# A change to a kernel

A Trainium2 kernel in Tile. Each change is traced through the code before it is run; then its result is given, and at the end why.

## The inputs

From the reference program:

~~~python
D_MODEL = 2048
BATCH = 1
SEQ = 256
DEPTH = 1
N_META = 16
BLOCK = 128
PAD = BLOCK - N_META
EPS = 1e-6
MASK_VALUE = -1e30
FOX_HEADS = 8
FOX_HEAD_DIM = D_MODEL // 16
FOX_WIDTH = FOX_HEADS * FOX_HEAD_DIM
GLA_HEADS = 4
GLA_KEY_WIDTH = D_MODEL // 2
GLA_VAL_WIDTH = D_MODEL
GLA_DK = GLA_KEY_WIDTH // GLA_HEADS
GLA_DV = GLA_VAL_WIDTH // GLA_HEADS
GLA_RANK = 16
GLA_TAU = 16.0
GLA_CHUNK = 64
D_FF = 4 * D_MODEL
SPLITS = (FOX_WIDTH, FOX_WIDTH, FOX_WIDTH, FOX_HEADS,
          GLA_KEY_WIDTH, GLA_KEY_WIDTH, GLA_VAL_WIDTH, GLA_VAL_WIDTH, GLA_RANK,
          D_MODEL, D_MODEL)
D_IN_PROJ = 3 * FOX_WIDTH + FOX_HEADS + 2 * GLA_KEY_WIDTH + 2 * GLA_VAL_WIDTH + GLA_RANK + 2 * D_MODEL
kernel_name = "fox_gla_gated_hybrid_block"
_drawn_inputs = setup_inputs
def setup_inputs(seed: int = 0) -> dict:
    key = jax.random.key(seed)
    ks = jax.random.split(key, 16)
    nrm = lambda k, shape, fan_in: jax.random.normal(k, shape, jnp.float32) * (fan_in ** -0.5)
    gain = lambda k, shape: 1.0 + 0.02 * jax.random.normal(k, shape, jnp.float32)
    return {
        "x": jax.random.normal(ks[0], (BATCH, SEQ, D_MODEL), jnp.float32),
        "meta_tokens": jax.random.normal(ks[1], (N_META, D_MODEL), jnp.float32),
        "norm_mix_g": gain(ks[2], (DEPTH, D_MODEL)),
        "w_in": nrm(ks[3], (DEPTH, D_MODEL, D_IN_PROJ), D_MODEL),
        "b_forget": jax.random.uniform(ks[4], (DEPTH, FOX_HEADS), jnp.float32, 1.0, 5.0),
        "w_alpha2": nrm(ks[5], (DEPTH, GLA_RANK, GLA_KEY_WIDTH), GLA_RANK),
        "b_alpha": 0.01 * jax.random.normal(ks[6], (DEPTH, GLA_KEY_WIDTH), jnp.float32),
        "gla_norm_g": gain(ks[7], (DEPTH, GLA_VAL_WIDTH)),
        "w_o_fox": nrm(ks[8], (DEPTH, FOX_WIDTH, D_MODEL), FOX_WIDTH),
        "w_o_gla": nrm(ks[9], (DEPTH, GLA_VAL_WIDTH, D_MODEL), GLA_VAL_WIDTH),
        "w_out": nrm(ks[10], (DEPTH, D_MODEL, D_MODEL), D_MODEL),
        "norm_mlp_g": gain(ks[11], (DEPTH, D_MODEL)),
        "w_ff1": nrm(ks[12], (DEPTH, D_MODEL, D_FF), D_MODEL),
        "w_ff2": nrm(ks[13], (DEPTH, D_FF, D_MODEL), D_FF),
        "final_norm_g": gain(ks[14], (D_MODEL,)),
    }
def setup_inputs(seed=0):
    import zlib
    import numpy as np
    out = dict(_drawn_inputs(seed))
    spreads = {}
    factors = {'norm_mix_g': 3.667,
     'b_alpha': 8.0,
     'gla_norm_g': 8.0,
     'norm_mlp_g': 11.643,
     'final_norm_g': 7.759}
    for name, (base, spread) in spreads.items():
        noise = np.random.default_rng([zlib.crc32(name.encode()), seed]).standard_normal(out[name].shape)
        drawn = base * np.exp(spread * noise) if base else spread * noise
        out[name] = __import__('jax').numpy.asarray(drawn.astype(out[name].dtype))
    for name, factor in factors.items():
        out[name] = (out[name] * factor).astype(out[name].dtype)
    return out
~~~

## The kernel

This version passes the check below. Parts that the changes do not touch are left out, as marked.

~~~python
from contextlib import ExitStack
import concourse.bass as bass
import concourse.tile as tile
from concourse import mybir
from concourse._compat import with_exitstack
F32 = mybir.dt.float32
F32R = mybir.dt.float32r
BF16 = mybir.dt.bfloat16
I32 = mybir.dt.int32
AF = mybir.ActivationFunctionType
ALU = mybir.AluOpType
AX = mybir.AxisListType
PSUM = bass.MemoryType.PSUM
P = 128
D = 2048
KT = D // P
NM = 16
NT = 256
NA = NM + NT
EPS = 1e-6
FOX_H, FOX_D = 8, 128
GLA_H, GLA_DK, GLA_DV = 4, 256, 512
C = 64
R = (NM + C - 1, NM + 3 * C - 1, 2 * P - 1)
G1, G2 = P - NM, 2 * P - NM
Q = NT + (NT - G1) + NM
STACK = ((0, 0, 0), (16, 0, 0), (64, 1, 0), (96, 0, 1))
D_FF = 8192
NG = 4
MASKED = -1e30
BIG = 3.0e38
RAW = 5
NL = 4
SQ = 32
O_FQ, O_FK, O_FV, O_FF = 0, 1024, 2048, 3072
O_GQ, O_GK, O_GV, O_GR = 3080, 4104, 5128, 7176
O_GA, O_GF, O_GG = 9224, 9240, 11288
def stream():
    s = []
    for h in range(GLA_H):
        gates = [("in", O_GR + 512 * h + 128 * i, 0) for i in range(4)]
        keys = [("in", O_GK + 256 * h + 128 * i, 0) for i in range(2)]
# ... lines 43 to 55 left out
    for g in range(NG):
        s += [("ff1", 2048 * g + 128 * j, 0) for j in range(KT)]
        s += [("ff2", 128 * j, 2048 * g) for j in range(KT)]
    return s
@with_exitstack
def trunk(ctx: ExitStack, tc: tile.TileContext, hT, w_small, w_all, consts, w_alpha2, out):
    nc = tc.nc
    serial = [0]
    def nm(s):
        serial[0] += 1
        return f"{s}_{serial[0]}"
    const = ctx.enter_context(tc.tile_pool(name="const", bufs=1))
    keep = ctx.enter_context(tc.tile_pool(name="keep", bufs=1))
    wp = ctx.enter_context(tc.tile_pool(name="wp", bufs=5))
    tmp = ctx.enter_context(tc.tile_pool(name="tmp", bufs=2))
    dram = ctx.enter_context(tc.tile_pool(name="dram", bufs=1, space=bass.MemoryType.DRAM))
    pg = ctx.enter_context(tc.tile_pool(name="pg", bufs=3, space=PSUM))
    px = ctx.enter_context(tc.tile_pool(name="px", bufs=5, space=PSUM))
    cum = ExitStack()
    lin = cum.enter_context(tc.tile_pool(name="lin", bufs=1))
    def bank(pool, s):
        return pool.tile([P, 512], F32, tag="bank", name=nm(s))
    pin = tc.keep_in_program_order
    waiting = []
    def later(n, fn):
        waiting.append([n, fn])
    def issued():
        for e in list(waiting):
            e[0] -= 1
            if e[0] <= 0:
                waiting.remove(e)
                e[1]()
    def flush():
        while waiting:
            issued()
    chunk = [0]
    HK = KT // 2
    def pair():
        return wp.tile([P, HK, 2, P], F32R, tag="wt", name=nm("wt"))
    def weight_half(c, i, hi=None):
        raw = wp.tile([P, HK * P], F32, tag="raw", name=nm("raw"), bufs=RAW)
        both = pair()
        lo = both[:, :, 1, :]
        if hi is None:
            hi = both[:, :, 0, :]
        def step(k0, n):
            k = slice(k0, k0 + n)
            cols = slice(k0 * P, (k0 + n) * P)
            nc.sync.dma_start(raw[:, cols], w_all[c][:, i * HK * P + cols.start : i * HK * P + cols.stop])
            r = raw.rearrange("p (k m) -> p k m", m=P)[:, k, :]
            nc.scalar.copy(hi[:, k, :], r)
            nc.vector.tensor_tensor(lo[:, k, :], r, hi[:, k, :].bitcast(F32), op=ALU.subtract)
        return hi, lo, step
    def next_weights(keep_hi=None):
        c = chunk[0]
        chunk[0] += 1
        parts = []
        for i in range(2):
            hi, lo, step = weight_half(c, i, None if keep_hi is None else keep_hi[:, HK * i : HK * (i + 1), :])
            step(0, HK)
            parts.append((hi, lo))
        return lambda k: (parts[k // HK][0][:, k % HK, :], parts[k // HK][1][:, k % HK, :])
    def mac2(ps, hi, lo, x, first, last):
        nc.tensor.matmul(ps, hi, x, start=first, stop=False)
        nc.tensor.matmul(ps[:, 0:NT], lo, x[:, 0, :], start=False, stop=last)
    def gemm2(w, x, k0=0, nk=KT):
        ps = bank(pg, "ps")
        for k in range(nk):
            hi, lo = w(k0 + k)
            mac2(ps, hi, lo, x[k], k == 0, k == nk - 1)
        issued()
        return ps
    def gemm_all(w, x, n=NA):
        ps = bank(pg, "psa")
        for k in range(KT):
            hi, lo = w(k)
            nc.tensor.matmul(ps[:, 0:n], hi, x[:, k, 0, :], start=(k == 0), stop=False)
            nc.tensor.matmul(ps[:, 0:n], lo, x[:, k, 0, :], start=False, stop=False)
            nc.tensor.matmul(ps[:, 0:n], hi, x[:, k, 1, :], start=False, stop=(k == KT - 1))
        issued()
        return ps
    evicted = [None]
    def total(ps, t=None):
        b = tmp.tile([P, NT], F32, tag="evb", name=nm("evb"))
        nc.scalar.copy(b, ps[:, NT:512])
        if t is None:
            t = tmp.tile([P, NT], F32, tag="evt", name=nm("evt"), bufs=4)
        evicted[0] = nc.vector.tensor_tensor(t, ps[:, 0:NT], b, op=ALU.add)
        return t
    def split_to(dst_hi, dst_lo, src):
        nc.scalar.copy(dst_hi, src)
        nc.vector.tensor_tensor(dst_lo, src, dst_hi.bitcast(F32), op=ALU.subtract)
    def split(pool, tag, src, bufs=None):
        kw = {} if bufs is None else {"bufs": bufs}
        hi = pool.tile(list(src.shape), F32R, tag=tag + "h", name=nm(tag + "h"), **kw)
        lo = pool.tile(list(src.shape), F32R, tag=tag + "l", name=nm(tag + "l"), **kw)
        split_to(hi, lo, src)
        return hi, lo
    def three(out, lhs, rhs, first, last):
        nc.tensor.matmul(out, lhs[0], rhs[0], start=first, stop=False)
        nc.tensor.matmul(out, lhs[0], rhs[1], start=False, stop=False)
        nc.tensor.matmul(out, lhs[1], rhs[0], start=False, stop=last)
    ones = const.tile([P, NA], F32, name="ones")
    nc.vector.memset(ones, 1.0)
    ones_r = const.tile([P, P], F32R, name="ones_r")
    nc.scalar.copy(ones_r, ones[:, 0:P])
    def root(sums, n, scale, room=None):
        if room is None:
            room = [tmp.tile([P, 3], F32, tag=t, name=nm(t))[:, 0:n] for t in ("rv", "ry", "ri", "rr")]
        v, y, i, r = room
        i = i.bitcast(I32)
        nc.vector.tensor_scalar(v, sums, scale, EPS, op0=ALU.mult, op1=ALU.add)
        nc.vector.tensor_scalar(i, v.bitcast(I32), 1, None, op0=ALU.logical_shift_right)
        nc.vector.tensor_scalar(y.bitcast(I32), i, -1.0, 1597463007.0, op0=ALU.mult, op1=ALU.add)
        for _ in range(3):
            nc.vector.tensor_tensor(r, y, y, op=ALU.mult)
            nc.vector.scalar_tensor_tensor(r, r, -0.5, v, op0=ALU.mult, op1=ALU.mult)
            nc.vector.scalar_tensor_tensor(y, r, 1.5, y, op0=ALU.add, op1=ALU.mult)
        return y
    def token_sums(ps, parts, tiles):
        for c, t in enumerate(tiles):
            for i, p in enumerate(parts):
                nc.tensor.matmul(ps[:, c : c + 1], p[:, t : t + P], ones[:, 0:1], start=(i == 0),
                                 stop=(i == len(parts) - 1))
    def spread(ps, y, tiles, n):
        d = tmp.tile([P, NA], F32, tag="diag", name=nm("diag"), bufs=1)[:, 0:n]
        done = 0
        for c, t in enumerate(tiles):
            nc.vector.tensor_scalar(d[:, done : t + P], ident[:, done - t :], y[:, c : c + 1], None,
                                    op0=ALU.mult)
            done = t + P
        nc.tensor.matmul(ps[:, 0:n], ones[:, 0:P], d, start=True, stop=True)
    def operand(pool, name, size, places, tag):
        t = pool.tile([P, size], F32R, tag=tag, name=nm(name))
        rows = []
        for at, gap in places:
            both = t[:, at : at + 2 * gap].rearrange("p (o t) -> p o t", t=gap) if at + 2 * gap <= size else None
            rows.append(both[:, :, 0:NT])
        return rows
    S1, S2 = 10264, 8244
    AT_S1 = [(40 + 512 * k, NT) for k in range(KT)]
    AT_S2 = [(16 + 512 * k, NT) for k in range(KT)]
    h = keep.tile([P, KT, NA + 3], F32, name="h")
    x = keep.tile([P, S1], F32R, tag="s1", name="x")
    x = x[:, 24 : 24 + 640 * KT].rearrange("p (k o t) -> p k o t", o=2, t=320)[:, :, :, 0:NA]
    xt = [x[:, k, :, NM:NA] for k in range(KT)]
    cons = const.tile([P, 426], F32, name="cons")
    eps = cons[:, 425:426]
    nc.vector.memset(eps, EPS)
    ident, scan = cons[:, 0:P], cons[:, P : P + NA]
    ggn, ba, bf = cons[:, 400:416], cons[:, 416:424], cons[:, 424:425]
    room = keep.tile([P, KT * 2 * NT], F32, tag="s2", name="room")
    at_room = [0]
    def take(*shape):
        n = 1
        for d in shape:
            n *= d
        ap = room[:, at_room[0] : at_room[0] + n]
        at_room[0] += n
        if len(shape) == 2:
            ap = ap.rearrange("p (a b) -> p a b", b=shape[1])
        return ap
    wsm = take(KT, 40)
    wa2 = take(1024)
    nc.gpsimd.memset(wa2, 0.0)
    def gain(i, k):
        return h[:, k, NA + i : NA + i + 1]
    NF = 7
    warm = bank(px, "warm")
# ... lines 225 to 232 left out
    def first_weights(c0, n, k0):
        raw = wp.tile([P, HK * P], F32, tag="raw", name=nm("raw"), bufs=RAW)
        both = pair()[:, 0 : 2 * n].rearrange("p (c k) o m -> p c k o m", k=2)
        hi, lo = both[:, :, :, 0, :], both[:, :, :, 1, :]
        r = raw[:, 0 : 2 * n * P].rearrange("p (c k m) -> p c k m", k=2, m=P)
        def load(k, nk):
            rows = w_all[c0 : c0 + n, :, (k0 + k) * P : (k0 + k + nk) * P]
            pin(nc.sync.dma_start(r[:, :, k : k + nk, :], rows.rearrange("c p (k m) -> p c k m", m=P)))
        def cut(k, nk, at):
            ks = slice(k, k + nk)
            at(nc.scalar.copy(hi[:, :, ks, :], r[:, :, ks, :]))
            at(nc.vector.tensor_tensor(lo[:, :, ks, :], r[:, :, ks, :], hi[:, :, ks, :].bitcast(F32),
                                       op=ALU.subtract))
        return hi, lo, load, cut
    def load_h(eng, k0, n):
        pin(eng.dma_start(h[:, k0 : k0 + n, :], hT[:, k0 : k0 + n, :]))
    def square(q):
        sq = acc if q == 0 else sqs[q % 2]
        pin(nc.scalar.activation(sq, h[:, 4 * q : 4 * q + 4, 0:NA], AF.Square))
        if q:
            nc.vector.tensor_tensor(acc, acc, sq, op=ALU.add)
    stages = {}
    def load_stage(s):
        stages[s] = [first_weights(c0, n, 2 * s) for c0, n in ((0, 4), (4, 3))]
        for k in range(2) if s < 2 else (0,):
            if s == 1:
                load_h(nc.sync, 2 + k, 1)
            for hi, lo, load, cut in stages[s]:
                load(k, 1 if s < 2 else 2)
            if s == k == 0:
                load_h(nc.sync, 1, 1)
# ... lines 264 to 270 left out
    for s in range(KT // 2):
# ... lines 272 to 275 left out
        for kk in range(2):
            k = 2 * s + kk
            at = pin if s < 2 else lambda ins: ins
            if k == 0:
                at(nc.vector.tensor_scalar(x[:, k, 0, :], h[:, k, 0:NA], gain(0, k), None, op0=ALU.mult))
            else:
                at(nc.scalar.activation(x[:, k, 0, :], h[:, k, 0:NA], AF.Identity, scale=gain(0, k)))
            at(nc.vector.scalar_tensor_tensor(x[:, k, 1, :], h[:, k, 0:NA], gain(0, k),
                                              x[:, k, 0, :].bitcast(F32), op0=ALU.mult, op1=ALU.subtract))
            for hi, lo, load, cut in (wa, wb):
                if s < 2:
                    cut(kk, 1, at)
                elif kk == 0:
                    cut(0, 2, at)
            at = [(w[0][:, c, kk, :], w[1][:, c, kk, :]) for w, n in ((wa, 4), (wb, 3)) for c in range(n)]
            st, sp = k == 0, k == KT - 1
            for c, (hi, lo) in enumerate(at):
                ps = first_ps[c]
                if c < NF - 1:
                    nc.tensor.matmul(ps, hi, x[:, k, :, NM:NA], start=st, stop=False)
                else:
                    nc.tensor.matmul(ps[:, 0:NA], hi, x[:, k, 0, :], start=st, stop=False)
                    nc.tensor.matmul(ps[:, 0:NA], hi, x[:, k, 1, :], start=False, stop=False)
            for c, (hi, lo) in enumerate(at):
                ps = first_ps[c]
                if c < NF - 1:
                    nc.tensor.matmul(ps[:, 0:NT], lo, x[:, k, 0, NM:NA], start=False, stop=sp)
                else:
                    nc.tensor.matmul(ps[:, 0:NA], lo, x[:, k, 0, :], start=False, stop=sp)
        if s % 2:
            square(s // 2)
# ... lines 307 to 309 left out
    for at, _, _ in STACK:
# ... lines 311 to 314 left out
    for i in range(2):
        both = pair()
        w = both[:, :, 0, :]
        nc.gpsimd.memset(both.bitcast(F32), 0.0)
        ws = wsm[:, HK * i : HK * (i + 1), :]
        for at, n, src in ((0, 16, 0), (32, 8, 32), (64, 16, 0), (96, 16, 0)):
            nc.scalar.copy(w[:, :, at : at + n], ws[:, :, src : src + n])
        for at, n, src in ((16, 16, 0), (48, 8, 32)):
# ... lines 323 to 326 left out
    rb = keep.tile([P, NA], F32, tag="rb", name="rb")
    norm1 = {}
    def norm1_sums():
        norm1["ps"] = bank(px, "prb")
        token_sums(norm1["ps"][:, 300:], [acc[:, 0, :]], tiles3)
        norm1["y"] = root(norm1["ps"][:, 300:303], 3, 1.0 / D)
    def norm1_spread():
        spread(norm1["ps"], norm1["y"], tiles3, NA)
        nc.scalar.copy(rb, norm1["ps"][:, 0:NA])
    rbt = rb[:, NM:NA]
    fl, fb, fc = ga[32:40], fc[32:40], fc[32:40]
    stack = lin.tile([P, 1024], F32R, name="stack_w"), lin.tile([P, NA], F32R, name="stack_g")
    decay += [lin.tile([P, 2, Q + NA], F32, name=f"decay{i}") for i in range(2, GLA_H)]
    def stack_decays():
        w, g = stack
        nc.scalar.copy(w, wa2)
        nc.scalar.copy(g, ga)
        for at, lower_w, lower_g in STACK:
            rows = slice(at, at + 16)
            if lower_w:
                nc.vector.tensor_tensor(w[rows], wa2[rows], w[rows].bitcast(F32), op=ALU.subtract)
            if lower_g:
                nc.vector.tensor_tensor(g[rows], ga[rows], g[rows].bitcast(F32), op=ALU.subtract)
    def decays(hd):
# ... lines 351 to 354 left out
        for i in range(2):
# ... lines 356 to 360 left out
            nc.vector.tensor_scalar(zm[:, i, :], z, b, 0.0, op0=ALU.add, op1=ALU.min)
        nc.scalar.activation(za, za, AF.Exp, scale=-1.0)
        nc.scalar.activation(za, za, AF.Ln, bias=1.0)
        nc.vector.tensor_tensor(zm, zm, za, op=ALU.subtract)
        for i in range(2):
            nc.vector.tensor_tensor_scan(za[:, i, :], ones, zm[:, i, :], 0.0, op0=ALU.mult, op1=ALU.add)
        ref = tmp.tile([P, 2, 3], F32, tag="ref", name=nm("ref"))
        neg = tmp.tile([P, 2, 3], F32, tag="neg", name=nm("neg"))
        nc.vector.tensor_scalar(ref[:, :, 0:2], za[:, :, R[0] : R[1] + 1 : R[1] - R[0]], 1.0 / 16.0, None, op0=ALU.mult)
        nc.vector.tensor_scalar(ref[:, :, 2:3], za[:, :, R[2] : R[2] + 1], 1.0 / 16.0, None, op0=ALU.mult)
        nc.vector.tensor_scalar(neg, ref, -1.0, None, op0=ALU.mult)
        at = 0
        for n, g in ((NT, 0), (NT - G1, 1), (NM, 2)):
            for i in range(2):
                nc.scalar.activation(decay[hd][:, i, at : at + n], za[:, i, NA - n :], AF.Exp, scale=1.0 / 16.0,
                                     bias=neg[:, i, g : g + 1])
            at += n
        for g in range(3):
            t = slice(P * g, min(P * (g + 1), NA))
            for i in range(2):
                nc.scalar.activation(decay[hd][:, i, Q + t.start : Q + t.stop], za[:, i, t], AF.Exp, scale=-1.0 / 16.0,
                                     bias=ref[:, i, g : g + 1])
    fdram = dram.tile([1, FOX_H * NA], F32, name="fdram")
    def forget():
        fa, fm = room[32:40, 0:NA], room[32:40, NA : 2 * NA]
        nc.vector.tensor_tensor(fl, fl, fb, op=ALU.add)
        nc.scalar.activation(fa, fl, AF.Abs, bias=bf[32:40, :])
        nc.vector.tensor_scalar(fm, fl, bf[32:40, :], 0.0, op0=ALU.add, op1=ALU.min)
        nc.scalar.activation(fa, fa, AF.Exp, scale=-1.0)
        nc.scalar.activation(fa, fa, AF.Ln, bias=1.0)
        nc.vector.tensor_tensor(fm, fm, fa, op=ALU.subtract)
        nc.vector.tensor_tensor_scan(fc, ones[32:40, :], fm, 0.0, op0=ALU.mult, op1=ALU.subtract)
        nc.gpsimd.dma_start(fdram.rearrange("o (h t) -> (o h) t", t=NA), fc)
    og_box = []
    def og_tile():
        if not og_box:
            og_box.append(operand(keep, "og", S2, AT_S2, "s2"))
        return og_box[0]
    def gla_gates(ts):
        sg = att.tile([P, 4, NT], F32, tag="sg", name=nm("sg"))
        for i in range(4):
            t = ts[i] if ts else total(gemm2(next_weights(), xt))
            nc.vector.tensor_tensor(t, t, rbt, op=ALU.mult)
            nc.scalar.activation(sg[:, i, :], t, AF.Sigmoid)
            nc.vector.tensor_tensor(sg[:, i, :], sg[:, i, :], t, op=ALU.mult)
        return sg
    def padded(pool, name, cols, dtype=F32):
        t = pool.tile([P, cols], dtype, name=name)
        nc.gpsimd.memset(t if dtype == F32 else t.bitcast(F32), 0.0)
        return t
    at0 = lin.tile([P, NT], F32, name="at0")
    at2 = padded(lin, "at2", SQ, F32R)
    at2f = lin.tile([P, SQ], F32, name="at2f")
    v0 = [lin.tile([P, GLA_DV], F32R, name=n) for n in ("v0h", "v0l")]
# ... lines 415 to 417 left out
    for step, base, mult in ((-NM, 0, 1), (NM, 0, -1)):
# ... lines 419 to 421 left out
    def gla_head(hd, sg, ready=None):
        ki = att.tile([P, 2, NA], F32, tag="ki", name=nm("ki"))
        q0 = ready[0] if ready else att.tile([P, 2, NT], F32, tag="qd", name=nm("qd"))
        q1 = att.tile([P, 2, NT - G1], F32, tag="q1", name=nm("q1"))
        q2 = att.tile([P, 2, NM], F32, tag="q2", name=nm("q2"))
        k2 = att.tile([P, 2, 2, NM], F32, tag="k2", name=nm("k2"))
# ... lines 428 to 438 left out
        nc.vector.tensor_tensor(q0, q0, e[:, :, 0:NT], op=ALU.mult)
        st = {}
        at1 = att.tile([P, NT - G1], F32, tag="at1", name=nm("at1"))
        def scores():
# ... lines 443 to 449 left out
            nc.scalar.copy(at1, p1)
            f = at2f[0:SQ]
            nc.vector.tensor_tensor(f.rearrange("p (j q) -> p j q", q=NM), p2.unsqueeze(1).to_broadcast([SQ, 2, NM]),
                                    diag[0:SQ].rearrange("p (j q) -> p j q", q=NM), op=ALU.mult)
            nc.scalar.copy(at2[0:SQ], f)
            nc.vector.tensor_tensor(at2[SQ : 2 * SQ], f, at2[0:SQ].bitcast(F32), op=ALU.subtract)
            nc.scalar.copy(at2[2 * SQ : 3 * SQ], f)
            for ap, n, base in ((at0[:, 0:G1], G1, NM), (at1[:, 0:P], P, 0)):
                nc.gpsimd.affine_select(ap, ap, pattern=[[1, n]], compare_op=ALU.is_ge, fill=0.0, base=base,
                                        channel_multiplier=-1)
        v1 = att.tile([P, GLA_DV], F32, tag="v1", name=nm("v1"))
        vT = att.tile([P, 8, 4, SQ], F32, tag="vT", name=nm("vT"))
        vE = att.tile([P, 4 * NM], F32, tag="vE", name=nm("vE"))
        def move():
            rows = dram.tile([2 * P, 4 * P], F32, tag="rows", name=nm("rows"), bufs=2)
            ends = dram.tile([P, 4 * NM], F32, tag="ends", name=nm("ends"), bufs=2)
            nc.gpsimd.dma_start(rows.rearrange("(g p) e -> p g e", p=P), vT.rearrange("p (g j) c s -> p g (j c s)", j=4))
            nc.gpsimd.dma_start(ends, vE)
            moved = st["moved"] = att.tile([P, 2, 4, 4, SQ], F32, tag="oT", name=nm("moved"))
            src = rows.rearrange("(b d) (j e) -> j d b e", d=SQ, e=P)
            for j in range(4):
                nc.gpsimd.dma_start(moved[SQ * j : SQ * (j + 1)].rearrange("p g i c s -> p (g i) (c s)"), src[j])
            moved = st["last"] = att.tile([P, 2, 4, SQ], F32, tag="last", name=nm("last"))
            src = ends.rearrange("(b d) (j e) -> j d b e", d=SQ, e=SQ)
            for j in range(2):
                for q in range(3):
                    nc.gpsimd.dma_start(moved[SQ * q : SQ * (q + 1), j], src[j])
        def turn():
            turned = att.tile([P, GLA_DV + 2 * P], F32, tag="vT", name=nm("turned"))
            for g, dst in ((0, turned), (1, v1)):
                for c in range(4):
                    nc.vector.transpose(dst[:, P * c : P * (c + 1)], st["moved"][:, g, :, c, :])
            n, low = 3 * SQ, slice(2 * SQ, 3 * SQ)
            end = turned[:, GLA_DV:]
            nc.vector.transpose(end[0:n], st["last"][0:n].rearrange("p j i s -> p (j i s)"))
            nc.scalar.copy(v2[0:n], end[0:n])
            nc.vector.tensor_tensor(v2[low], end[low], v2[low].bitcast(F32), op=ALU.subtract)
            split_to(*v0, turned[:, 0:GLA_DV])
        later(5, scores)
        for i in range(4):
            ps = gemm_all(next_weights(), x)
            nc.vector.tensor_tensor(vT[:, :, i, :], ps[:, 0 : 2 * P].rearrange("p (j s) -> p j s", s=SQ),
                                    rb[:, 0 : 2 * P].rearrange("p (j s) -> p j s", s=SQ), op=ALU.mult)
            nc.vector.tensor_tensor(vE[:, NM * i : NM * (i + 1)], ps[:, 2 * P : NA], rb[:, 2 * P :], op=ALU.mult)
        move()
        def outputs():
            with tc.issue_after(evicted[0].ins):
                turn()
            oT = st["oT"] = att.tile([P, 4, NT], F32, tag="oT", name=nm("oT"))
            a0 = split(att, "a0", at0)
            so = st["so"] = take(4, NT) if hd == 0 else att.tile([P, 4, NT], F32, tag="vT", name=nm("so"))
            po = [bank(px, "po").rearrange("p (j t) -> p j t", t=NT) for _ in range(2)]
            for c in range(4):
                three(po[c // 2][:, c % 2, :], [e[:, P * c : P * (c + 1)] for e in v0], a0, c % 2 == 0, False)
            for i, pj in enumerate(po):
                nc.tensor.matmul(pj[:, :, G2:], v2[:, P * i : P * (i + 1)], at2, start=False, stop=False)
            for i, pj in enumerate(po):
                for j in range(2):
                    v = slice(P * (2 * i + j), P * (2 * i + j + 1))
                    nc.tensor.matmul(pj[:, j, G1:], v1[:, v], at1, start=False, stop=(j == 1))
                nc.scalar.copy(oT[:, 2 * i : 2 * i + 2, :], pj)
                nc.scalar.activation(so[:, 2 * i : 2 * i + 2, :], pj, AF.Square)
            nc.gpsimd.tensor_tensor(so[:, 0:2, :], so[:, 0:2, :], so[:, 2:4, :], op=ALU.add)
            nc.gpsimd.tensor_tensor(so[:, 0, :], so[:, 0, :], so[:, 1, :], op=ALU.add)
            if "sg" in st:
                gated()
            st["sq"] = split(att, "a0", so[:, 0, :])
        def sums():
            pr = bank(px, "pr")[:, 0:NT]
            for i in range(2):
                nc.tensor.matmul(pr, ones_r, st["sq"][i], start=(i == 0), stop=(i == 1))
            st["y"] = root(pr, NT, 1.0 / GLA_DV, [st["so"][:, i, :] for i in (1, 2, 3, 3)])
        def gated():
            nc.gpsimd.tensor_tensor(st["oT"], st["oT"], st["sg"], op=ALU.mult)
        def scale():
            oT = st["oT"]
            for i in range(4):
                j = 4 * hd + i
                nc.vector.scalar_tensor_tensor(oT[:, i, :], oT[:, i, :], ggn[:, j : j + 1], st["y"], op0=ALU.mult,
                                               op1=ALU.mult)
                split_to(og_tile()[j][:, 0, :], og_tile()[j][:, 1, :], oT[:, i, :])
        later(3, outputs)
        later(4, sums)
        if sg is None:
            st["sg"] = gla_gates(None)
            gated()
            scale()
        else:
            st["sg"] = sg
            later(7, scale)
    att = cum.enter_context(tc.tile_pool(name="att", bufs=1, reuse_waits="tile"))
    ts = [total(ps) for ps in first_ps[0:4]]
    qd0 = att.tile([P, 2, NT], F32, tag="qd", name=nm("qd"))
    for tag, n in (("ki", 2 * NA), ("q1", 2 * (NT - G1)), ("q2", 2 * NM), ("k2", 4 * NM), ("at1", NT - G1), ("v1", GLA_DV)):
        att.tile([P, n], F32, tag=tag, name=nm(tag))
    for i in range(2):
        total(first_ps[4 + i], qd0[:, i, :])
    norm1_sums()
    ps = bank(pg, "psa")
    for k in range(KT):
        for o in range(2):
            nc.tensor.matmul(ps[:, 0:NA], small[k // HK][:, k % HK, :], x[:, k, o, :], start=(k == o == 0),
                             stop=(k == KT - 1 and o == 1))
    issued()
    norm1_spread()
    nc.vector.tensor_tensor(ga, ps[:, 0:NA], rb, op=ALU.mult)
    nc.gpsimd.dma_start(fb, ga[48:56])
    sg0 = gla_gates(ts[0:4])
    table = nc.scalar.preload_act_table_set("natural_log_exp_and_others")
    tc.keep_in_program_order(table)
    def with_table(fn, *args):
        with tc.issue_after(table.ins):
            fn(*args)
    for hd in range(GLA_H):
        later(1 + 3 * hd, lambda hd=hd: with_table(decays, hd))
    later(3 * GLA_H - 1, lambda: with_table(forget))
    gla_head(0, sg0, (qd0, first_ps[NF - 1]))
    for hd in range(1, GLA_H):
        gla_head(hd, None)
    flush()
    og = og_tile()
    cum.close()
    late = ctx.enter_context(tc.tile_pool(name="late", bufs=1, reuse_waits="tile"))
    of = late.tile([P, FOX_H, 2, NT], F32R, name="of")
    oft = [of[:, k] for k in range(FOX_H)]
    fox = ExitStack()
    att = fox.enter_context(tc.tile_pool(name="fox", bufs=2, reuse_waits="tile"))
    BL = ((0, NM + P, 0), (1, NA, NM + P))
    vcs = [padded(late, f"vc{i}", P, F32R) for i in range(2)]
    pcs = [padded(late, f"pc{i}", NM, F32R) for i in range(2)]
    own = padded(late, "own", 1)
    for q in range(3):
        nc.gpsimd.memset(own[SQ * q : SQ * (q + 1)], 1.0)
        nc.gpsimd.memset(own[SQ * q : SQ * q + NM], 0.0)
    def forget_sums(hd):
        t = att.tile([P, NA], F32, tag="negc", name=nm("negc"))
        nc.gpsimd.dma_start(t, fdram[:, NA * hd : NA * (hd + 1)].to_broadcast([P, NA]))
        return t
    sums = [forget_sums(0)]
    def fox_head(hd):
        fk = att.tile([P, NA], F32, tag="fk", name=nm("fk"))
        fq = att.tile([P, NT], F32, tag="fq", name=nm("fq"), bufs=1)
# ... lines 592 to 596 left out
        pr_ = att.tile([P, 416], F32, tag="pr", name=nm("pr"))
        st = att.tile([P, 8], F32, tag="st", name=nm("st"))
        nc0 = att.tile([P, NM + P], F32, tag="nc0", name=nm("nc0"))
# ... lines 600 to 603 left out
        for dst, src in ((nc0[:, NM:], negc[:, NM : NM + P]), (negc[:, NM + P :],) * 2):
            nc.gpsimd.affine_select(dst, src, pattern=[[-1, P]], compare_op=ALU.is_ge, fill=MASKED, base=0,
                                    channel_multiplier=1)
        box = {}
        def wide_scores():
            box["pq"] = bank(px, "pq")
            three(box["pq"][:, BL[1][2] :][:, 0:NA], fqs, fks, True, True)
        def scores():
            pq = box["pq"]
            nc.tensor.matmul(pq[:, 0 : BL[0][1]], fq[:, 0:P], fk[:, 0 : BL[0][1]], start=True, stop=True)
            for b, n, at0 in BL:
                pp = pr_[:, at0 : at0 + n]
                nc.vector.tensor_tensor_reduce(pp, pq[:, at0 : at0 + n], nc0 if b == 0 else negc, -1.0, BIG,
                                               op0=ALU.add, op1=ALU.min, accum_out=st[:, b : b + 1])
                nc.scalar.activation(pp, pp, AF.Exp, scale=-1.0, bias=st[:, b : b + 1],
                                     accum_out=st[:, 2 + b : 3 + b])
            nc.vector.reciprocal(st[:, 4:6], st[:, 2:4])
            for b, n, at0 in BL:
                pp = pr_[:, at0 : at0 + n]
                nc.vector.tensor_scalar(pp, pp, st[:, 4 + b : 5 + b], None, op0=ALU.mult)
        vT = att.tile([P, NA], F32, tag="vT", name=nm("vT"))
        vc, pc = vcs[hd % 2], pcs[hd % 2]
        q1 = NM + P
        rows = dram.tile([5 * P, P], F32, tag="fox_rows", name=nm("rows"), bufs=2)
        ends = dram.tile([6 * SQ, SQ], F32, tag="fox_ends", name=nm("ends"), bufs=2)
        grid = rows.rearrange("(g p) e -> p g e", p=P)
        rest = ends.rearrange("(b d) e -> d b e", d=SQ)
        def move_v():
            nc.gpsimd.dma_start(grid[:, 0:2, :], vT[:, 0 : 2 * P].rearrange("p (g e) -> p g e", e=P))
            nc.gpsimd.dma_start(ends[0:P], vT[:, NA - SQ :])
        def move_p():
            nc.gpsimd.dma_start(grid[:, 2, :], pr_[:, 0:P])
            nc.gpsimd.dma_start(grid[:, 3:5, :], pr_[:, q1 : q1 + 2 * P].rearrange("p (g e) -> p g e", e=P))
            last = pr_[P - SQ :, P:].rearrange("p (b e) -> p b e", e=SQ)[:, 0:9:8, :]
            nc.gpsimd.dma_start(rest[:, 4:6, :], last)
            moved = box["moved"] = att.tile([P, 5, 4, SQ], F32, tag="moved", name=nm("moved"), bufs=1)
            src = rows.rearrange("(b d) (j e) -> j d b e", d=SQ, e=SQ)
            for j in range(4):
                nc.gpsimd.dma_start(moved[SQ * j : SQ * (j + 1)].rearrange("p g i s -> p (g i) s"), src[j])
            last = box["last"] = att.tile([P, 6, SQ], F32, tag="last", name=nm("last"), bufs=1)
            for j in range(3):
                nc.gpsimd.dma_start(last[SQ * j : SQ * (j + 1)], rest)
        def turn():
            moved, n = box["moved"], 3 * SQ
            last = box["last"][0:n].rearrange("p b e -> p (b e)")
            pT = box["pT"] = att.tile([P, NM + P], F32, tag="pT", name=nm("pT"))
            vb = box["vb"] = att.tile([P, P], F32, tag="vb", name=nm("vb"), bufs=1)
            nc.gpsimd.memset(pT[:, 0:NM], 0.0)
            for dst, g in ((vT[:, 0:P], 0), (vb, 1), (pr_[:, q1 : q1 + P], 2), (pr_[:, q1 + P : q1 + 2 * P], 3),
                           (pT[:, NM:], 4)):
                nc.vector.transpose(dst, moved[:, g].rearrange("p i s -> p (i s)"))
            v_end, p_end = vT[0:n, P : 2 * P], pr_[0:n, 0 : 2 * SQ]
            nc.vector.transpose(v_end, last[:, 0:P])
            nc.vector.transpose(p_end, last[:, P:])
            nc.vector.tensor_copy(pT[0:NM, 0:NM], p_end[0:NM, NM : 2 * NM])
            nc.scalar.copy(vc[0:n], v_end)
            nc.vector.tensor_tensor(vc[2 * SQ : n], v_end[2 * SQ :], vc[2 * SQ : n].bitcast(F32), op=ALU.subtract)
            p_end = p_end[:, 3 * NM :]
            nc.scalar.activation(pc[0:n], p_end, AF.Identity, scale=own[0:n])
            nc.vector.scalar_tensor_tensor(pc[SQ : 2 * SQ], p_end[SQ : 2 * SQ], own[SQ : 2 * SQ],
                                           pc[SQ : 2 * SQ].bitcast(F32), op0=ALU.mult, op1=ALU.subtract)
            box["va"] = split(att, "va", vT[:, 0:P], 1)
            box["pa"] = split(att, "pa", pr_[:, q1 : q1 + 2 * P], 1)
        def wide_out():
            box["po"] = bank(px, "pof")
            three(box["po"][:, 0:NT], box["va"], box["pa"], True, False)
            nc.tensor.matmul(box["po"][:, NT - NM : NT], vc, pc, start=False, stop=False)
        def out_v():
            po = box["po"]
            nc.tensor.matmul(po[:, P - NM : NT], box["vb"], box["pT"], start=False, stop=True)
            nc.scalar.copy(of[:, hd, 0, :], po[:, 0:NT])
            nc.vector.tensor_tensor(of[:, hd, 1, :], po[:, 0:NT], of[:, hd, 0, :].bitcast(F32),
                                    op=ALU.subtract)
        steps.append((wide_scores, scores, wide_out, out_v, turn))
        later(1, lambda: fox_slot(hd))
        ps = gemm_all(next_weights(), x)
        evicted[0] = nc.vector.tensor_tensor(vT, ps[:, 0:NA], rb, op=ALU.mult)
# ... lines 681 to 683 left out
    def fox_slot(n):
        for hd, i in ((n - 2, 2), (n, 0), (n - 2, 3), (n, 1)):
            if hd >= 0:
                steps[hd][i]()
        if n:
            later(2 if n < FOX_H - 1 else 1, lambda: fox_turn(n - 1))
    def fox_turn(hd):
        with tc.issue_after(evicted[0].ins):
            steps[hd][4]()
    for hd in range(FOX_H):
        fox_head(hd)
    def gate():
        t = total(gemm2(next_weights(), xt))
        nc.gpsimd.tensor_tensor(t, t, rbt, op=ALU.mult)
        s = late.tile([P, NT], F32, tag="gate", name=nm("gate"), bufs=6)
        nc.scalar.activation(s, t, AF.Sigmoid)
        return s
    def fox_out(hd):
        steps[hd][2]()
        steps[hd][3]()
    later(2, lambda: fox_out(FOX_H - 2))
    later(3, lambda: fox_turn(FOX_H - 1))
    later(4, lambda: fox_out(FOX_H - 1))
    ahead = [gate() for _ in range(4)]
    flush()
    fox.close()
    mix = ExitStack()
    yf = mix.enter_context(tc.tile_pool(name="mix", bufs=1, reuse_waits="tile")).tile([P, KT, NT], F32, name="yf")
# ... lines 712 to 722 left out
    for j in range(KT):
        split_to(y[j][:, 0, :], y[j][:, 1, :], yf[:, j, :])
    mix.close()
    gat = ctx.enter_context(tc.tile_pool(name="gat", bufs=2, reuse_waits="tile"))
    ht = h[:, :, NM:NA]
    x2 = operand(keep, "x2", S2, AT_S2, "s2")
    def square_sum(j, acc):
        if j == 0:
            nc.scalar.activation(acc, ht[:, j, :], AF.Square)
        else:
            sq = gat.tile([P, NT], F32, tag="hsq", name=nm("hsq"))
            nc.scalar.activation(sq, ht[:, j, :], AF.Square)
            nc.gpsimd.tensor_tensor(acc, acc, sq, op=ALU.add)
    def add_residual(j, ps):
        nc.vector.tensor_tensor(ht[:, j, :], ps[:, 0:NT], ht[:, j, :], op=ALU.add)
        nc.vector.tensor_tensor(ht[:, j, :], ps[:, NT:512], ht[:, j, :], op=ALU.add)
    def last_root(s):
        q = tmp.tile([P, 3], F32, tag="rq", name=nm("rq"))[:, 0:1]
        pin(nc.scalar.activation(q, s, AF.Sqrt, scale=1.0 / D, bias=eps))
        v = tmp.tile([P, 3], F32, tag="rv", name=nm("rv"))[:, 0:1]
        pin(nc.vector.tensor_scalar(v, s, -0.5 / D, -0.5 * EPS, op0=ALU.mult, op1=ALU.add))
        y = tmp.tile([P, 3], F32, tag="ry", name=nm("ry"))[:, 0:1]
        pin(nc.vector.reciprocal(y, q))
        r = tmp.tile([P, 3], F32, tag="rr", name=nm("rr"))[:, 0:1]
        pin(nc.vector.scalar_tensor_tensor(r, y, y, v, op0=ALU.mult, op1=ALU.mult))
        pin(nc.vector.scalar_tensor_tensor(y, r, 1.5, y, op0=ALU.add, op1=ALU.mult))
        return y
    acc2 = gat.tile([P, NT], F32, tag="acc", name="acc2", bufs=1)
    for j in range(KT):
        add_residual(j, gemm2(next_weights(), y))
        nc.scalar.activation(x2[j][:, 0, :], ht[:, j, :], AF.Identity, scale=gain(1, j))
        nc.vector.scalar_tensor_tensor(x2[j][:, 1, :], ht[:, j, :], gain(1, j),
                                       x2[j][:, 0, :].bitcast(F32), op0=ALU.mult, op1=ALU.subtract)
        square_sum(j, acc2)
    r2b = keep.tile([P, NT], F32, tag="rb", name="r2b")
    box = {}
    def norm2_sums():
        box["ps"] = bank(px, "pn")
        token_sums(box["ps"][:, NT:], [acc2], (0, P))
        box["y"] = root(box["ps"][:, NT : NT + 2], 2, 1.0 / D)
    def norm2_spread():
        spread(box["ps"], box["y"], (0, P), NT)
        nc.scalar.copy(r2b, box["ps"][:, 0:NT])
    later(1, norm2_sums)
    later(2, norm2_spread)
    def relu2(a, f, ps):
        t = total(ps)
        nc.vector.scalar_tensor_tensor(t, t, 0.0, r2b, op0=ALU.max, op1=ALU.mult)
        s = gat.tile([P, NT], F32, tag="asq", name=nm("asq"))
        nc.vector.tensor_tensor(s, t, t, op=ALU.mult)
        split_to(a[f][:, 0, :], a[f][:, 1, :], s)
    acc = gat.tile([P, NT], F32, tag="acc", name="acc3", bufs=1)
    for g in range(NG):
        a = operand(keep, "a", S1, AT_S1, "s1")
        held = []
        for f in range(KT):
# ... lines 779 to 784 left out
            relu2(a, f, ps)
        last = g == NG - 1
        for j in range(KT - NL if last else KT):
            add_residual(j, gemm2(next_weights(), a))
            if last:
                square_sum(j, acc)
                nc.scalar.activation(ht[:, j, :], ht[:, j, :], AF.Identity, scale=gain(2, j))
                if j == 0:
                    tc.keep_in_program_order(nc.scalar.preload_act_table_set("sqrt_and_others"))
    whi = keep.tile([P, NL, KT, P], F32R, tag="s2", name="whi_last")
    ends = []
    def lower(n):
        j, ps = KT - NL + n, bank(pg if n < 3 else px, "ps")
        w = next_weights(whi[:, n])
        for k in range(KT):
            pin(nc.tensor.matmul(ps[:, 0:NT], w(k)[1], a[k][:, 0, :], start=(k == 0), stop=(k == KT - 1)))
        nc.vector.tensor_tensor(ht[:, j, :], ps[:, 0:NT], ht[:, j, :], op=ALU.add)
        ends.append((j, w, ps))
    def half(t0, before, after):
        tok = slice(t0, t0 + P)
        for n in range(NL):
# ... lines 806 to 814 left out
            sq = gat.tile([P, P], F32, tag="sq", name=nm("sq"))
            pin(nc.scalar.activation(sq, ht[:, j, tok], AF.Square))
            pin(nc.scalar.activation(ht[:, j, tok], ht[:, j, tok], AF.Identity, scale=gain(2, j)))
            if n < NL - 1:
                nc.gpsimd.tensor_tensor(acc[:, tok], acc[:, tok], sq, op=ALU.add)
            after.get(n, none)()
        return sq
    pn = [bank(px, "pn3") for _ in range(2)]
    scaled = late.tile([P, 2, KT, P], F32, tag="of", name="scaled")
    box = {}
    none = lambda: None
    def root_of(i, sq):
        tok = slice(P * i, P * (i + 1))
        pin(nc.tensor.matmul(pn[i][:, P : P + 1], acc[:, tok], ones[:, 0:1], start=True, stop=False))
        pin(nc.tensor.matmul(pn[i][:, P : P + 1], sq, ones[:, 0:1], start=False, stop=True))
        box[i] = last_root(pn[i][:, P : P + 1])
    def spread_last(i):
        if i:
            for _ in range(3):
                pin(nc.tensor.matmul(pn[0][:, NT : NT + P], ones[:, 0:P], ones[:, 0:P], start=True, stop=True))
        pin(nc.tensor.matmul(pn[i][:, 0:P], box[i].to_broadcast([P, P]), ident, start=True, stop=True))
    def scale(i, j0, n, queue):
        tok = slice(P * i, P * (i + 1))
        o = scaled[:, i, j0 : j0 + n, :]
        pin(nc.vector.tensor_tensor(o, ht[:, j0 : j0 + n, tok], pn[i][:, 0:P].unsqueeze(1).to_broadcast([P, n, P]),
                                    op=ALU.mult))
        queue.dma_start(out[i][:, j0 : j0 + n, :], o)
    def first_half(j0):
        scale(0, j0, 4, nc.sync)
        scale(0, j0 + 4, 4, nc.sync)
# ... lines 845 to 851 left out
def kernel(**inputs):
# ... lines 853 to 857 left out
    def tiled(v):
        return np.ascontiguousarray(v.reshape(-1, P).T)
    def kxm(w):
        k, m = w.shape
        return w.reshape(k // P, P, m).transpose(1, 0, 2)
# ... lines 863 to 895 left out
    args = [nc.dram_tensor(f"{k}_dram", v.shape, mybir.dt.from_np(v.dtype), kind="ExternalInput").ap()
            for k, v in arrays.items()]
    out = nc.dram_tensor("out_dram", (2, P, KT, P), F32, kind="ExternalOutput").ap()
# ... lines 899 to 904 left out
~~~

## The check

Each version is built for the chip and then run in the instruction-level simulator with its race detector on. The run must end, and the outputs must be finite and agree with the reference within bounds. A version can fail by a data race, a semaphore race, a deadlock, NaN or inf, wrong values, a read of memory that it has not written, or a refusal by the build. The simulator fills memory that was never written with NaN and refuses most reads of bytes that still belong to an earlier tile. Tile gives a tile its slot at its first write; tiles of one tag take their slots in the order in which the code first writes them, while other ready work may be reordered; a deadlock over slots is found when the kernel is built. The race detector takes semaphore waits and drains, with what follows from them, as order. Queue order serves between TensorE's matmuls and transposes, except in the row-tile case below; on another engine it does not order a compute instruction's write after an earlier compute instruction's read, whatever the distance. It also counts as data races, when nothing orders them, two engines on one PSUM bank and 32-partition quadrant, reads included; two matmuls from different row tiles of one tiling mode into one bank and quadrant; and two Pool instructions in which different Q7 cores both read or both write the same 16 partitions, the cores being counted from each operand's start partition. A wait on an engine's compute instruction covers its earlier compute instructions. Most reads of SBUF or PSUM bytes last written under another tensor's name are refused, padding included.

## Change 1, to the kernel above

~~~diff
--- before.py
+++ after.py
@@ -520,23 +520,28 @@
                 nc.tensor.matmul(pr, ones_r, st["sq"][i], start=(i == 0), stop=(i == 1))
             st["y"] = root(pr, NT, 1.0 / GLA_DV, [st["so"][:, i, :] for i in (1, 2, 3, 3)])
         def gated():
-            nc.gpsimd.tensor_tensor(st["oT"], st["oT"], st["sg"], op=ALU.mult)
-        def scale():
-            oT = st["oT"]
+            nc.vector.tensor_tensor(st["oT"], st["oT"], st["sg"], op=ALU.mult)
+        def factor():
             for i in range(4):
                 j = 4 * hd + i
-                nc.vector.scalar_tensor_tensor(oT[:, i, :], oT[:, i, :], ggn[:, j : j + 1], st["y"], op0=ALU.mult,
-                                               op1=ALU.mult)
-                split_to(og_tile()[j][:, 0, :], og_tile()[j][:, 1, :], oT[:, i, :])
+                nc.vector.scalar_tensor_tensor(og_tile()[j][:, 1, :].bitcast(F32), st["oT"][:, i, :], ggn[:, j : j + 1],
+                                               st["y"], op0=ALU.mult, op1=ALU.mult)
+        def parts():
+            for j in range(4 * hd, 4 * hd + 4):
+                hi, lo = og_tile()[j][:, 0, :], og_tile()[j][:, 1, :]
+                split_to(hi, lo, lo.bitcast(F32))
         later(3, outputs)
         later(4, sums)
         if sg is None:
             st["sg"] = gla_gates(None)
             gated()
-            scale()
+            factor()
+            if hd < GLA_H - 1:
+                parts()
         else:
             st["sg"] = sg
-            later(7, scale)
+            later(7, lambda: (factor(), parts()))
+        return parts
     att = cum.enter_context(tc.tile_pool(name="att", bufs=1, reuse_waits="tile"))
     ts = [total(ps) for ps in first_ps[0:4]]
     qd0 = att.tile([P, 2, NT], F32, tag="qd", name=nm("qd"))
@@ -565,8 +570,9 @@
     later(3 * GLA_H - 1, lambda: with_table(forget))
     gla_head(0, sg0, (qd0, first_ps[NF - 1]))
     for hd in range(1, GLA_H):
-        gla_head(hd, None)
+        last_parts = gla_head(hd, None)
     flush()
+    later(2, last_parts)
     og = og_tile()
     cum.close()
     late = ctx.enter_context(tc.tile_pool(name="late", bufs=1, reuse_waits="tile"))
~~~

### Trace

1. The diff, hunk by hunk.
- `gated` moves from `nc.gpsimd` to `nc.vector`. It touches `oT`, `sg` (SBUF, fp32).
- `scale` is replaced by `factor`. Four `scalar_tensor_tensor` write `og_tile()[j][:, 1, :].bitcast(F32)` directly from `oT`, `ggn` and `st["y"]`, so they no longer rewrite `oT`.
- `parts` is new. It runs `split_to(hi, lo, lo.bitcast(F32))`, with the source and the low part on the same bytes.
- For `sg is None`: `gated`, `factor`, and `parts` at once for heads 1 and 2. For head 3 `parts` is returned. Head 0 runs `later(7, lambda: (factor(), parts()))`.
- The call site keeps `last_parts` and queues it by `later(2, last_parts)` after `flush()`, before `cum.close()`.
No pool, tag or shape changes. The buffers are `og` (pool `keep`, tag "s2") and `oT` (pool `att`).

2. `gated` on VectorE. Operands are `oT` and `sg`, both [P, 4, NT] fp32 in SBUF, both full height, starting at partition 0. Two SBUF inputs start in the same quadrant, and no PSUM is involved. For heads 1..3 `so` is still summed on gpsimd, and `gated` touches other tiles. Tile orders the `oT` write after the ScalarE copies `nc.scalar.copy(oT[...], pj)`. Legal.

3. `parts`, operands. `hi` is written by `nc.scalar.copy(hi, lo.bitcast(F32))`. Then VectorE does `tensor_tensor(lo, lo.bitcast(F32), hi.bitcast(F32), op=ALU.subtract)`. Could the in-place subtraction spoil its own source? Output and first input name the same elements in the same order, and `tensor_tensor` has no 2-port mode by the Trainium skill's VectorE page, so each element is read before its own place is written. The scalar read of `lo` precedes the vector write through the tracked dependency, and the vector reads `hi` after the copy. The value is v − round(v), as before. The final writers of both halves write through F32R access patterns. Values are right.

4. Deferred `parts` of head 3. `flush()` empties `waiting`, then `later(2, last_parts)` puts [2, fn]. The first `gemm_all` of `fox_head(0)` calls `issued()`: the count of `last_parts` goes 2→1. At its second gemm `last_parts` runs. `og` is consumed only in the mix part (its lines are left out), after `flush()` that follows the `ahead` gates. `parts` names only `og_tile()`, which lives in `keep`, so `cum.close()` takes nothing from it. The closure's `hd` is gla_head's parameter, 3, giving j = 12..15. This place closes.

5. `factor`, heads 1..3. `st["so"]` is `att.tile(... tag="vT")`, `st["y"]` lies in it, and `og` is already live from head 0 if head 0's factor comes first. Head 0's entry is queued with 7 after its own four gemms, thus gemm 11 counted from head 0's first. Head 1 uses four gemm_all and then `gla_gates(None)` with four gemm2, so gemms 5..12. Head 0's `factor` is traced at gemm 11, before head 1's `factor` after gemm 12. Head 0 thus makes the first write of `og`.

6. `factor`, head 0, first trip. i = 0, j = 0. The instruction is `scalar_tensor_tensor(og_tile()[0][:, 1, :].bitcast(F32), st["oT"][:, 0, :], ggn[:, 0:1], st["y"], ...)`. `og_box` is empty, so `og_tile()` runs `operand(keep, "og", S2, AT_S2, "s2")`, a new tile of [P, 8244] under tag "s2" in `keep`, and `keep` has `bufs=1`. Who holds that one slot? `room = keep.tile([P, KT * 2 * NT], F32, tag="s2", name="room")` does, with 8192 columns. The same slot serves both.

7. Where does head 0's `y` lie? `so = st["so"] = take(4, NT) if hd == 0 else att.tile(...)`. `take` returns `room[:, at_room[0] : at_room[0] + n]`, a view of `room`. `sums` calls `root(pr, NT, 1.0 / GLA_DV, [st["so"][:, i, :] for i in (1, 2, 3, 3)])`. In `root`, `v, y, i, r = room` gives y = `so[:, 2, :]`, and `return y` hands that view back without a copy. `st["y"]` of head 0 is therefore a part of tile `room`.

8. Does this close a cycle? The release of `room` waits for every accessor of `room`, among them the four `factor` instructions, since each reads `st["y"]`. The first of them is also the first write of `og`, which needs the slot that `room` holds. The instruction would have to finish its read before the slot is given, and have the slot before it can start. It waits on itself.

9. Was the earlier form subject to the same wait? In it the `scalar_tensor_tensor` wrote `oT` in place, with output in `att`. Only `split_to` wrote `og`, reading `oT`. For i = 1..3 the scalings read `y` and touched no `og`, so they could be scheduled while the first ScalarE copy into `og` waited for the slot. After the fourth, `room` had no pending reader and `og` got its place. The change puts the read of `room` and the write of `og` into one instruction, and reordering cannot part them.

10. Could an earlier writer give `og` its slot before `factor`? `og_tile()` is called only in `factor`, in `parts` and after the flush at `og = og_tile()`. `parts` of head 0 comes after its `factor`. Nothing else in the printed code writes `og`. Even an earlier write would have to wait for `room`, whose readers still include `factor`. The other users of `room` (among them `forget`, at gemm 11 and queued before head 0's entry; `stack_decays`; the lines left out in `decays`) add readers but remove none.

11. Remaining place: the bitcast of an F32R output to F32. `both.bitcast(F32)` is already a memset target and `y.bitcast(I32)` an output, so the form is accepted. No new tile adds space.

12. Weighing. The in-place split, the moved `gated` and the deferred `parts` all hold. The fault in steps 6 to 8 is met on every schedule: head 0's first `factor` instruction reads `room` and claims the single "s2" slot that `room` occupies. The forecast is a deadlock over the slot, found while the kernel is built, before any value is computed.

Verdict before the run: it deadlocks (chance of passing: 4 in 100).

### Result

The version deadlocked.

~~~text
DeadlockException: Deadlock detected!
Tile og_179_1590 (needed by I-1591, InstTensorScalarPtr from kernel.py::527) is waiting for a slot of tag 's2' of pool 'keep' (bufs=1); all of that tag's slots are held by room_86.
Tile moved_187_1670 (needed by I-1671, InstDMACopy from kernel.py::471) is waiting for a slot of tag 'oT' of pool 'att' (bufs=1); all of that tag's slots are held by oT_139_1258.
Tile psa_281_2399 (needed by I-2400, InstMatmult from kernel.py::132) is waiting for a slot of tag 'bank' of pool 'pg' (bufs=3); all of that tag's slots are held by psa_266_2216, psa_271_2277, psa_276_2338.
Tile wt_298_2538 (needed by I-2540, InstTensorCopy from kernel.py::106) is waiting for a slot of tag 'wt' of pool 'wp' (bufs=5); all of that tag's slots are held by wt_278_2390, wt_280_2395, wt_288_2468, wt_290_2473, wt_296_2533.
Tile raw_331_2765 (needed by I-2767, InstDMACopy from kernel.py::104) is waiting for a slot of tag 'raw' of pool 'wp' (bufs=5); all of that tag's slots are held by raw_297_2537, raw_302_2582, raw_304_2587, raw_318_2682, raw_320_2687.
If the tiles on a line above must be live at the same time, raise bufs= for their tag or give some of them another tag.
  line 905, in kernel: with tile.TileContext(nc, schedule_with_timeline_sim=True) as tc:
~~~

## Trying a fix

Step 8 found it: og_179_1590, needed by I-1591, is `factor`'s first write, and room_86 holds the one 's2' slot. A repair must finish head 0's reads of `room` before writing `og`; scaling in `oT` does so without new space.

~~~diff
--- before.py
+++ after.py
@@ -525,10 +525,11 @@
             for i in range(4):
                 j = 4 * hd + i
-                nc.vector.scalar_tensor_tensor(og_tile()[j][:, 1, :].bitcast(F32), st["oT"][:, i, :], ggn[:, j : j + 1],
+                dst = og_tile()[j][:, 1, :].bitcast(F32) if hd else st["oT"][:, i, :]
+                nc.vector.scalar_tensor_tensor(dst, st["oT"][:, i, :], ggn[:, j : j + 1],
                                                st["y"], op0=ALU.mult, op1=ALU.mult)
         def parts():
             for j in range(4 * hd, 4 * hd + 4):
                 hi, lo = og_tile()[j][:, 0, :], og_tile()[j][:, 1, :]
-                split_to(hi, lo, lo.bitcast(F32))
+                split_to(hi, lo, lo.bitcast(F32) if hd else st["oT"][:, j, :])
         later(3, outputs)
         later(4, sums)
~~~

Head 0's four scalings now read `room` and write only `oT`, so `room` can be released before the first copy into `og`. Heads 1 to 3 keep the direct write, with `og` already live, and the deferred `parts` of head 3 still names no tile of `att`. `oT` of head 0 is held until its split, as in the passing kernel. What remains is the F32 write into an F32R tile and the deferral, neither yet run; both look sound. Chance of passing: 86 in 100.

The patched version was refused by the build.

~~~text
DOES NOT COMPILE: [INTERNAL_ERROR] [NCC_INLA001] Unhandled exception with message: === BIR verification failed ===
Reason: Instruction output is consumed by FP32r matmult I-5839 but is not rounded to FP32r
Instruction: I-1964
Opcode: TensorScalarPtr
Instruction Source: (TensorScalarPtr: I-1964)Source Kernel "kernel:"File "kernel.py",line 528
Output index: 0
Argument AP:
Access Pattern: [[8244,128],[1,256]]
Offset: 2320
Memory Location: {og_179_1594}@SB<0,78496>(128x32976)#Internal DebugInfo: <og_179_1594||[128, 8244]>
[cut]
~~~

### A second try, on top of the first

The slot deadlock is gone; a second fault that it hid now shows. The message, cut at its end, refuses I-1964: its output in og_179_1594 is consumed by matmul I-5839 without being rounded to FP32r. Offset 2320 is 16 + 512·4 + 256, so it is the low part of column block 4, head 1's first `factor` write. The line that sets it off is `og_tile()[j][:, 1, :].bitcast(F32)` as the destination; the later F32R subtraction does not satisfy the build, so step 11 is wrong there. One repair is fp32 scratch outside `og` that outlives `att`, as head 3's `parts` runs after `cum.close()`. The four [P, NT] slots of `evt` in `tmp` fit heads 1 to 3; head 0 stays in `oT`.

~~~diff
--- before.py
+++ after.py
@@ -523,7 +523,9 @@
             nc.vector.tensor_tensor(st["oT"], st["oT"], st["sg"], op=ALU.mult)
         def factor():
+            st["v"] = []
             for i in range(4):
                 j = 4 * hd + i
-                dst = og_tile()[j][:, 1, :].bitcast(F32) if hd else st["oT"][:, i, :]
+                dst = tmp.tile([P, NT], F32, tag="evt", name=nm("evt"), bufs=4) if hd else st["oT"][:, i, :]
+                st["v"].append(dst)
                 nc.vector.scalar_tensor_tensor(dst, st["oT"][:, i, :], ggn[:, j : j + 1],
                                                st["y"], op0=ALU.mult, op1=ALU.mult)
@@ -531,5 +533,5 @@
             for j in range(4 * hd, 4 * hd + 4):
                 hi, lo = og_tile()[j][:, 0, :], og_tile()[j][:, 1, :]
-                split_to(hi, lo, lo.bitcast(F32) if hd else st["oT"][:, j, :])
+                split_to(hi, lo, st["v"][j - 4 * hd])
         later(3, outputs)
         later(4, sums)
~~~

Now only `split_to` writes `og`, through F32R patterns as in the passing kernel, so the rounding check has nothing left to refuse there. The tag `evt` keeps four slots, so no space is added. Head 3 holds all four until its queued `parts`, which needs only `factor` and the live `og`; any later `evt` tile waits for that without a cycle. The risk is an unseen use in the left-out fox lines, which is small. Chance of passing: 88 in 100.

The patched version passed the check.

The run confirms the patched version in the check; no chip ran it. The patch cures both faults: `factor` no longer writes `og`, whose printed writes all go through `split_to`. It gives up the direct write and in-place split, and head 0 rewrites `oT` again. Until its queued `parts`, head 3 occupies all four `evt` slots. The move of `gated` and the deferral were never run alone.

## Why change 1 failed

A tile gets its slot at its first write, as the check's text says, and the slot is free only after the last accessor of the tile that held it; the message names `room_86` as the holder. Before the change, scaling in `oT` let every read of `y` finish before `split_to` first wrote `og`.

The second rule comes from the build: it refused an fp32 result, not rounded, in a tile that an FP32r matmul consumes, and a later rounded write over the same bytes did not excuse it. Fp32 memsets of such tiles, as of `at2` in the passing kernel, are accepted.

On a chip. The build stops while the instructions are being ordered, so no program exists and nothing reaches a chip.

The trace in hindsight. The forecast of a deadlock was right, by the real cause: steps 6 to 8 decided it, and step 9 found what protected the earlier form. `room` has 16 · 2 · 256 = 8192 columns, `og` 8244.

Step 11 does not stand: the first try's run refused the fp32 write into `og`, which the deadlock had hidden. The `I32` output that the step cites lies in an fp32 tile, and the memset fills an FP32R tile with a constant; neither is a computed fp32 result stored for an FP32r matmul. With that write falls the in-place split, which step 12 passed; its arithmetic in step 3 was never run.

Step 5's gemm numbers count only the value and gate gemms of a head. `stream()` has two key chunks per head, of which `first_ps` can supply only one to head 0, so the left-out lines of `gla_head` likely hold further gemms. The order that it concludes holds: head 0's entry runs seven gemms after head 0's last, and head 1 has at least eight before its own `factor`.

Step 4's count for `last_parts` rested on left-out lines of `fox_head`, and the place where `og` is used on the left-out mix lines. The patched version passed with that deferral in place, reading `tmp` instead of `og`.

To carry over. When a change alters which instruction first writes a tile, trace every operand that this instruction reads, views handed back by helpers included, and see whether it lies in the tile whose slot must be taken over. If one operand lies there, the first write waits on its own read; a cycle also arises if another reader of the old tile depends on that first write. Check too that the new write has the dtype that the tile's consumers demand: writing a computed result into an FP32r tile through an fp32 view may be refused even when a rounded write follows.
